# Start-up reordering: input loaded in column halves behind the first weight chunk, transposes interleaved with the value projection

A Trainium2 kernel in raw Bass, reviewed for correctness before it was run.

## The reference

~~~python
import numpy as np
import jax, jax.numpy as jnp
from jax import lax
D_MODEL = 1024
BATCH = 1
SEQ = 512
DEPTH = 1
CHUNK = 64
HEAD_DIM = 64
N_HEADS_SB = 8
N_HEADS_CA = 8
D_SB = N_HEADS_SB * HEAD_DIM
D_CA = N_HEADS_CA * HEAD_DIM
D_MIX = D_SB + D_CA
QUERY_BLOCK = 128
LEFT_CHUNKS = 8
BAND = (LEFT_CHUNKS + 1) * CHUNK
REL_CLIP = 128
N_GROUPS = 4
EXPERTS_PER_GROUP = 8
TOP_K = 2
D_EXPERT = 256
LN_EPS = 1e-5
DEEPNORM_ALPHA = (2.0 * DEPTH) ** 0.25
DEEPNORM_BETA = (8.0 * DEPTH) ** -0.25
kernel_name = "hybrid_stickbreak_chunkrel_hmoe_deepnorm"
def layer_norm(x, g, b):
    xf = x.astype(jnp.float32)
    mu = jnp.mean(xf, axis=-1, keepdims=True)
    var = jnp.mean(jnp.square(xf - mu), axis=-1, keepdims=True)
    return ((xf - mu) * lax.rsqrt(var + LN_EPS)).astype(x.dtype) * g + b
def stick_breaking_attention(q, k, v):
    seq = q.shape[2]
    scale = HEAD_DIM ** -0.5
    outs = []
    for start in range(0, seq, QUERY_BLOCK):
        end = start + QUERY_BLOCK
        qb = q[:, :, start:end]
        kp = k[:, :, :end]
        vp = v[:, :, :end]
        z = jnp.einsum('bhqd,bhkd->bhqk', qb, kp).astype(jnp.float32) * scale
        t_pos = start + jnp.arange(QUERY_BLOCK)[:, None]
        s_pos = jnp.arange(end)[None, :]
        causal = s_pos < t_pos
        log_fail = jnp.where(causal, jax.nn.log_sigmoid(-z), 0.0)
        between = lax.cumsum(log_fail, axis=3, reverse=True) - log_fail
        w = jnp.where(causal, jnp.exp(jax.nn.log_sigmoid(z) + between), 0.0)
        outs.append(jnp.einsum('bhqk,bhkd->bhqd', w.astype(v.dtype), vp))
    return jnp.concatenate(outs, axis=2)
def chunked_rel_attention(q, k, v, rel_bias):
    b, h, s, dh = q.shape
    nc = s // CHUNK
    scale = HEAD_DIM ** -0.5
    qc = q.reshape(b, h, nc, CHUNK, dh)
    def band(t):
        t = t.reshape(b, h, nc, CHUNK, dh)
        tp = jnp.pad(t, ((0, 0), (0, 0), (LEFT_CHUNKS, 0), (0, 0), (0, 0)))
        return jnp.concatenate([tp[:, :, i:i + nc] for i in range(LEFT_CHUNKS + 1)], axis=3)
    kb, vb = band(k), band(v)
    scores = jnp.einsum('bhcqd,bhckd->bhcqk', qc, kb).astype(jnp.float32) * scale
    rel = np.arange(CHUNK)[:, None] + LEFT_CHUNKS * CHUNK - np.arange(BAND)[None, :]
    rel_idx = np.clip(rel, -REL_CLIP, REL_CLIP) + REL_CLIP
    bias = rel_bias[:, rel_idx].astype(jnp.float32)
    chunk_ok = (np.arange(nc)[:, None] - LEFT_CHUNKS + np.arange(LEFT_CHUNKS + 1)[None, :]) >= 0
    key_ok = np.repeat(chunk_ok, CHUNK, axis=1)
    scores = scores + bias[None, :, None]
    scores = jnp.where(key_ok[None, None, :, None, :], scores, -1e30)
    p = jax.nn.softmax(scores, axis=-1)
    out = jnp.einsum('bhcqk,bhckd->bhcqd', p.astype(v.dtype), vb)
    return out.reshape(b, h, s, dh)
def hybrid_mixer(x, w_in, w_out, rel_bias):
    b, s, _ = x.shape
    proj = x @ w_in
    cuts = list(np.cumsum([D_SB, D_SB, D_SB, D_CA, D_CA]))
    qa, ka, va, qc, kc, vc = jnp.split(proj, cuts, axis=-1)
    def heads(t, n):
        return t.reshape(b, s, n, HEAD_DIM).transpose(0, 2, 1, 3)
    def merge(t):
        return t.transpose(0, 2, 1, 3).reshape(b, s, -1)
    ya = stick_breaking_attention(heads(qa, N_HEADS_SB), heads(ka, N_HEADS_SB), heads(va, N_HEADS_SB))
    yc = chunked_rel_attention(heads(qc, N_HEADS_CA), heads(kc, N_HEADS_CA), heads(vc, N_HEADS_CA), rel_bias)
    y = jnp.concatenate([merge(ya), merge(yc)], axis=-1)
    return y @ w_out
def hierarchical_moe(x, w_group, b_group, w_expert, b_expert, w_gate, w_up, w_down):
    g_logits = (x @ w_group).astype(jnp.float32) + b_group
    g_prob = jax.nn.softmax(g_logits, axis=-1)
    g_gate, g_idx = lax.top_k(g_prob, 1)
    e_logits_all = jnp.einsum('bsd,gde->bsge', x, w_expert).astype(jnp.float32) + b_expert
    e_logits = jnp.take_along_axis(e_logits_all, g_idx[..., None], axis=2)[:, :, 0]
    e_prob = jax.nn.softmax(e_logits, axis=-1)
    e_gate, e_idx = lax.top_k(e_prob, TOP_K)
    e_gate = e_gate / jnp.sum(e_gate, axis=-1, keepdims=True)
    combine = jnp.sum(jax.nn.one_hot(e_idx, EXPERTS_PER_GROUP, dtype=jnp.float32)
                      * e_gate[..., None], axis=2) * g_gate
    group_mask = jax.nn.one_hot(g_idx[..., 0], N_GROUPS, dtype=jnp.float32)
    y = jnp.zeros_like(x)
    for g in range(N_GROUPS):
        cw = (combine * group_mask[..., g:g + 1]).astype(x.dtype)
        hid = jax.nn.silu(jnp.einsum('bsd,edf->bsef', x, w_gate[g])) * jnp.einsum('bsd,edf->bsef', x, w_up[g])
        y = y + jnp.einsum('bsef,efd->bsd', hid * cw[..., None], w_down[g])
    return y
def setup_inputs(seed: int = 0) -> dict:
    key = jax.random.key(seed)
    ks = jax.random.split(key, 16)
    f32 = jnp.float32
    d = D_MODEL
    x = jax.random.normal(ks[0], (BATCH, SEQ, d), f32)
    w_in = jax.random.normal(ks[1], (DEPTH, d, 3 * D_SB + 3 * D_CA), f32) * d ** -0.5
    col_scale = jnp.concatenate([
        jnp.ones((2 * D_SB,), f32), jnp.full((D_SB,), DEEPNORM_BETA, f32),
        jnp.ones((2 * D_CA,), f32), jnp.full((D_CA,), DEEPNORM_BETA, f32)])
    w_in = w_in * col_scale
    w_out = jax.random.normal(ks[2], (DEPTH, D_MIX, d), f32) * D_MIX ** -0.5 * DEEPNORM_BETA
    rel_bias = jax.random.normal(ks[3], (DEPTH, N_HEADS_CA, 2 * REL_CLIP + 1), f32) * 0.1
    ln1_g = 1.0 + 0.01 * jax.random.normal(ks[4], (DEPTH, d), f32)
    ln1_b = 0.01 * jax.random.normal(ks[5], (DEPTH, d), f32)
    w_group = jax.random.normal(ks[6], (DEPTH, d, N_GROUPS), f32) * d ** -0.5
    b_group = 0.01 * jax.random.normal(ks[7], (DEPTH, N_GROUPS), f32)
    w_expert = jax.random.normal(ks[8], (DEPTH, N_GROUPS, d, EXPERTS_PER_GROUP), f32) * d ** -0.5
    b_expert = 0.01 * jax.random.normal(ks[9], (DEPTH, N_GROUPS, EXPERTS_PER_GROUP), f32)
    eshape = (DEPTH, N_GROUPS, EXPERTS_PER_GROUP)
    w_gate = jax.random.normal(ks[10], eshape + (d, D_EXPERT), f32) * d ** -0.5
    w_up = jax.random.normal(ks[11], eshape + (d, D_EXPERT), f32) * d ** -0.5 * DEEPNORM_BETA
    w_down = jax.random.normal(ks[12], eshape + (D_EXPERT, d), f32) * D_EXPERT ** -0.5 * DEEPNORM_BETA
    ln2_g = 1.0 + 0.01 * jax.random.normal(ks[13], (DEPTH, d), f32)
    ln2_b = 0.01 * jax.random.normal(ks[14], (DEPTH, d), f32)
    return {"x": x, "w_in": w_in, "w_out": w_out, "rel_bias": rel_bias,
            "ln1_g": ln1_g, "ln1_b": ln1_b, "w_group": w_group, "b_group": b_group,
            "w_expert": w_expert, "b_expert": b_expert, "w_gate": w_gate, "w_up": w_up,
            "w_down": w_down, "ln2_g": ln2_g, "ln2_b": ln2_b}
def reference(x, w_in, w_out, rel_bias, ln1_g, ln1_b, w_group, b_group, w_expert, b_expert,
              w_gate, w_up, w_down, ln2_g, ln2_b):
    for l in range(DEPTH):
        mix = hybrid_mixer(x, w_in[l], w_out[l], rel_bias[l])
        x = layer_norm(DEEPNORM_ALPHA * x + mix, ln1_g[l], ln1_b[l])
        ffn = hierarchical_moe(x, w_group[l], b_group[l], w_expert[l], b_expert[l],
                               w_gate[l], w_up[l], w_down[l])
        x = layer_norm(DEEPNORM_ALPHA * x + ffn, ln2_g[l], ln2_b[l])
    return x
_drawn_inputs = setup_inputs
def setup_inputs(seed=0):
    import zlib
    import numpy as np
    out = dict(_drawn_inputs(seed))
    spreads = {}
    factors = {'rel_bias': 8.0,
     'ln1_g': 4.53,
     'ln1_b': 4.153,
     'b_group': 8.0,
     'b_expert': 8.0,
     'ln2_g': 5.481,
     'ln2_b': 5.744}
    for name, (base, spread) in spreads.items():
        noise = np.random.default_rng([zlib.crc32(name.encode()), seed]).standard_normal(out[name].shape)
        drawn = base * np.exp(spread * noise) if base else spread * noise
        out[name] = __import__('jax').numpy.asarray(drawn.astype(out[name].dtype))
    for name, factor in factors.items():
        out[name] = (out[name] * factor).astype(out[name].dtype)
    return out
~~~

## The kernel before

This version passed the check below.

Parts that the change does not touch are left out, as marked.

~~~python
from contextlib import ExitStack
import concourse.bass as bass
from concourse import mybir
F32 = mybir.dt.float32
F32R = mybir.dt.float32r
BF16 = mybir.dt.bfloat16
I32 = mybir.dt.int32
ALU = mybir.AluOpType
ACT = mybir.ActivationFunctionType
AX = mybir.AxisListType
P = 128
NEG = -1e30
BIG = 64.0
FAR = 1 << 20
LN_EPS = 1e-5
ds = bass.ds
def build(nc, x, w_in, w_out, rel_bias, ln1_g, ln1_b, w_group, b_group, w_expert, b_expert,
          w_gate, w_up, w_down, ln2_g, ln2_b, out):
    DEPTH, D, _ = w_in.shape
    S = x.shape[1]
    T = S // P
    KD = D // P
    DH = 64
    D_SB = D // 2
    PAIRS_SB = D_SB // P
    PAIRS = D // P
    HEADS_CA = rel_bias.shape[1]
    REL = rel_bias.shape[2]
    CLIP = REL // 2
    G = w_group.shape[2]
    EG = w_expert.shape[3]
    E = G * EG
    F = w_gate.shape[4]
    FB = F // P
    ALPHA = (2.0 * DEPTH) ** 0.25
    SCALE = DH ** -0.5
    SLOTS = 64
    RING = 7
    MOE_PAIRS = E // 2
    LAST = MOE_PAIRS - 1
    assert DEPTH == 1 and T == 4 and KD == 8 and E == 32 and FB == 2 and PAIRS_SB == 4
    CHUNKS_V = KD
    FIRST_QK = CHUNKS_V
    FIRST_OUT = FIRST_QK + 2 * PAIRS
    CHUNKS = FIRST_OUT + KD
    UNITS = T
    W = [(b + 1) * P for b in range(T)]
    h_dram = nc.dram_tensor("h_rows", [S, D], F32).ap()
    y_dram = nc.dram_tensor("expert_rows", [2 * S, D], F32).ap()
    NEAR = 2 * P
    LINE = NEAR + P - 1
    line_dram = nc.dram_tensor("bias_lines", [HEADS_CA, LINE], F32).ap()
    with ExitStack() as ctx:
# ... lines 54 to 66 left out
        def sem(name):
            return ctx.enter_context(nc.semaphore(name))
        hx = sb("hx", [P, T, D])
        b_route = sb("b_route", [P, G + E])
        gain_T = sb("gain_T", [P, KD])
        shift_T = sb("shift_T", [P, KD])
        ident = sb("ident", [P, P])
        eps = sb("eps", [P, 1])
        row_sum = sb("row_sum", [P, 2 * T])
# ... lines 76 to 99 left out
        top[0] = arena
        xT_hi = sb("xT_hi", [P, KD, S], F32R)
        xT_lo = sb("xT_lo", [P, KD, S], F32R)
        values = sb("values", [P, T, D])
        bias = sb("bias", [P, HEADS_CA, S])
        turned = at("turned", [P, HEADS_CA, NEAR], F32, top[0])
        Z = sb("Z", [P, 2, 2, S])
        fail = sb("fail", [P, 2, 2, S + 2])
# ... lines 108 to 118 left out
        SLOT = (2 * KD * F + FB * D) * 4
        line = at("line", [HEADS_CA, LINE], F32, mask_off)
        rb = at("rb", [HEADS_CA, REL], F32, mask_off + 4096)
        squares_off = top[0]
        squares = sb("squares", [P, 2, D])
# ... lines 124 to 198 left out
        bank = ctx.enter_context(nc.psum_tensor("bank", [P, 8, 512], F32))
        SC = bank[:, 0:2, :]
        TR = [bank[:, 2, :], bank[:, 3, :]]
        PQ, PK = bank[:, 4, :], bank[:, 5, :]
        YT = [bank[:, 6, :], bank[:, 7, :]]
        XE = bank[:, 6:8, :].rearrange("p b (c s) -> p (b c) s", s=2 * SLOTS)
        GATE = [bank[0:SLOTS, 4 + i, 0:F] for i in range(2)]
        UP = [bank[SLOTS:2 * SLOTS, 4 + i, 0:F] for i in range(2)]
        HT = [bank[:, 2 + i, 0:FB * SLOTS].rearrange("p (b s) -> p b s", b=FB) for i in range(2)]
        DN = [[bank[j * SLOTS:(j + 1) * SLOTS, i, :] for j in range(2)] for i in range(2)]
        s_x = [sem(f"s_x{t}") for t in range(T)]
        s_ident = sem("s_ident")
        s_const = sem("s_const")
        s_rb = sem("s_rb"); s_line = sem("s_line"); s_line_out = sem("s_line_out"); s_bias = sem("s_bias")
        s_bmask = sem("s_bmask")
        s_xT = sem("s_xT"); s_xTh = sem("s_xTh"); s_xTl = sem("s_xTl")
        s_raw = [sem("s_raw0"), sem("s_raw1")]
        s_hi = sem("s_hi"); s_lo = sem("s_lo"); s_vused = sem("s_vused"); s_oused = sem("s_oused")
# ... lines 217 to 251 left out
        s_res1 = sem("s_res1"); s_out = sem("s_out")
        x_v = x.rearrange("a (t p) d -> p (a t) d", p=P)
        out_v = out.rearrange("a (t p) d -> p (a t) d", p=P)
        h_v = h_dram.rearrange("(t p) d -> p t d", p=P)
# ... lines 256 to 259 left out
        w_down_v = w_down.rearrange("l g e (b p) d -> p (l g e) b d", p=P)
        y_v = y_dram.rearrange("(k t p) d -> p k t d", k=2, p=P)
        def everywhere(row, n):
            return bass.AP(row.tensor, row.offset, [[0, P], [1, n]])
        PLACED = 8
        EARLY_AT = [(PAIRS - 2, 1), (PAIRS - 2, 3), (PAIRS - 1, 0), (PAIRS - 1, 1)]
        BY_PE = T - 2
        def half(h):
            return slice(h * SLOTS, (h + 1) * SLOTS)
        STICK, SOFT = "stick-breaking", "softmax"
        ORDER = list(range(T - 1, -1, -1))
        ALL = PAIRS * UNITS
        FIRST_SOFT = PAIRS_SB * UNITS
        DELAY = 2
        STEPS = 2 * KD // UNITS
        def parts(u):
            i, o = u // UNITS, u % UNITS
            return i, o, ORDER[o], STICK if i < PAIRS_SB else SOFT
        block = ctx.enter_context(nc.Block())
        @block.sync
        def _(sp):
            for t in range(T):
                sp.dma_start(hx[:, t, :], x_v[:, t, :]).then_inc(s_x[t], 16)
            def chunk_free(n):
                if not isinstance(n, int) or n >= 2:
                    sp.wait_ge(s_hi, n - 1)
                    sp.wait_ge(s_lo, n - 1)
            for n in range(CHUNKS_V):
                chunk_free(n)
                src = bass.AP(w_in_v.tensor, w_in_v[:, n, 2 * D_SB:2 * D_SB + 1].offset,
                              [[3 * D, P], [3 * D_SB, 2], [1, D_SB]])
                sp.dma_start(raw[:, n % 2, :].rearrange("p (g j) -> p g j", g=2), src).then_inc(s_raw[n % 2], 16)
            for first_col, first_pair, pairs in ((0, 0, PAIRS_SB), (3 * D_SB, PAIRS_SB, PAIRS - PAIRS_SB)):
                with sp.Fori(0, pairs) as i:
                    for j in range(2):
                        chunk_free(FIRST_QK + 2 * first_pair + j + 2 * i)
                        sp.nop(nofuse=True)
                        src = w_in_v[:, :, ds(first_col + (1 - j) * D_SB + P * i, P)]
                        sp.dma_start(raw[:, j, :].rearrange("p (c m) -> p c m", c=KD), src).then_inc(s_raw[j], 16)
                if first_pair == 0:
                    sp.wait_ge(s_xe0, 1)
                    sp.dma_start(y_dram.rearrange("(n p) d -> p n d", p=P),
                                 xe[:, :].unsqueeze(1).broadcast_to([P, 2 * T, D])).then_inc(s_zero, 16)
                    sp.dma_start(gain_T[:, :], ln1_g[0].rearrange("(p c) -> p c", p=P)).then_inc(s_rw, 16)
                    sp.dma_start(shift_T[:, :], ln1_b[0].rearrange("(p c) -> p c", p=P)).then_inc(s_rw, 16)
                    sp.dma_start(b_route[:, 0:G], everywhere(b_group[0], G)).then_inc(s_rw, 16)
                    sp.dma_start(b_route[:, G:], everywhere(b_expert[0], E)).then_inc(s_rw, 16)
                    with nc.allow_non_contiguous_dma(reason="router weights, once, short rows"):
                        sp.dma_start(w_route[:, :, 0:G], w_group[0].rearrange("(p c) g -> p c g", p=P)
                                     ).then_inc(s_rw, 16)
# ... lines 310 to 312 left out
            def expert_matrix(r, e, which):
                one = slice(e, e + 1) if isinstance(e, int) else ds(e, 1)
                if which == 0:
                    sp.dma_start(gate_w[r][:, :, :].rearrange("p c f -> p (c f)"),
# ... lines 317 to 345 left out
            for t in range(T):
                sp.wait_ge(s_h, t + 1)
                sp.dma_start(h_v[:, t, :], hx[:, t, :]).then_inc(s_hst, 16)
            expert_weights(5, 5)
            sp.wait_ge(s_sq, T)
# ... lines 351 to 353 left out
            with sp.If(n_passes > 1):
# ... lines 355 to 372 left out
                for h in range(2):
                    one = slice(h, h + 1)
                    sp.dma_start(gate_w[h][:, :, :].rearrange("p c f -> p (c f)"),
                                 w_gate_v[:, one, :].rearrange("p e n -> p (e n)")).then_inc(x_again[h], 16)
# ... lines 377 to 408 left out
            for t in range(T):
                sp.wait_ge(s_h, T + t + 1)
                sp.dma_start(out_v[:, t, :], hx[:, t, :]).then_inc(s_out, 16)
            sp.wait_ge(s_out, 16 * T)
        @block.gpsimd
        def _(pool):
            pool.dma_start(rb[:, :], rel_bias[0]).then_inc(s_rb, 16)
            pool.memset(ident[:, :], 0.0).then_inc(s_ident, 1)
            pool.wait_ge(s_ident, 1)
            pool.affine_select(out=ident[:, :], in_=ident[:, :], compare_op=ALU.not_equal, fill=1.0, base=0,
                               pattern=[[-1, P]], channel_multiplier=1).then_inc(s_ident, 1)
            pool.memset(fail[:, :, :, S:], 1.0).then_inc(s_one, 1)
            pool.memset(ones[:, :], 1.0).then_inc(s_const, 1)
            pool.memset(ones_f[:, :], 1.0).then_inc(s_dot, 1)
            pool.iota(iota_i[:, :], pattern=[[1, SLOTS]], base=0, channel_multiplier=0).then_inc(s_const, 1)
            pool.iota(ids_i[:, :, :, 0], pattern=[[0, 2], [P, T]], base=1, channel_multiplier=1).then_inc(s_const, 1)
            pool.iota(ids_i[:, :, :, 1], pattern=[[S, 2], [P, T]], base=1, channel_multiplier=1).then_inc(s_const, 1)
            pool.memset(eps[:, :], LN_EPS).then_inc(s_const, 1)
            pool.wait_ge(s_const, 5)
            pool.affine_select(out=before[:, :], in_=ones[:, 0:1].to_broadcast([P, P]), compare_op=ALU.is_gt, fill=0.0, base=0,
                               pattern=[[1, P]], channel_multiplier=-1).then_inc(s_const, 1)
            pool.wait_ge(s_line, 2)
            pool.dma_start(line_dram, line[:, :]).then_inc(s_line_out, 16)
            pool.wait_ge(s_line_out, 16)
            pool.dma_start(turned[:, :, :], bass.AP(line_dram.tensor, 0, [[1, P], [LINE, HEADS_CA], [1, NEAR]])
                           ).then_inc(s_bias, 16)
            def low_part(n, slot):
                pool.wait_ge(s_hi, n + 1)
                hi, lo = ((out_hi[(n - FIRST_OUT) % 4], out_lo[(n - FIRST_OUT) % 4]) if n >= FIRST_OUT
                          else (w_hi[:, slot, :], w_lo[:, slot, :]))
                nc.gpsimd.tensor_tensor(lo[:, :], raw[:, slot, :], hi[:, :].bitcast(F32), ALU.subtract).then_inc(s_lo, 1)
            for n in range(FIRST_QK + 4):
                low_part(n, n % 2)
            def strictly_before(u):
                for sem_, buf, none in ((s_fail, fail, 1.0), (s_z, Z, 0.0)):
                    pool.wait_ge(sem_, u + 1)
                    own = buf[:, u % 2, :, S - P:S]
                    pool.affine_select(out=own, in_=own, compare_op=ALU.is_gt, fill=none, base=0,
                                       pattern=[[0, 2], [-1, P]], channel_multiplier=1).then_inc(s_masked, 1)
            for u in range(ALL):
                i, o, b, kind = parts(u)
                if kind == STICK:
                    strictly_before(u)
                if o == 0 and 1 <= i < PAIRS - 1:
                    low_part(FIRST_QK + 3 + 2 * i, 1)
                if o == 2 and i + 2 < PAIRS:
                    low_part(FIRST_QK + 4 + 2 * i, 0)
                if (i, o) in EARLY_AT:
                    low_part(FIRST_OUT + EARLY_AT.index((i, o)), EARLY_AT.index((i, o)) % 2)
            for n in range(FIRST_OUT + 4, CHUNKS):
                low_part(n, n % 2)
            pool.wait_ge(s_logit, T)
            pool.memset(xe[:, :], 0.0).then_inc(s_xe0, 1)
# ... lines 462 to 464 left out
            def get(m):
# ... lines 466 to 470 left out
                pool.indirect_dma_start(
                    out=xe[:, :], out_offset=None, in_=h_dram,
                    in_offset=bass.IndirectOffsetOnAxis(ap=idx_all[:, 0, m:m + 1], axis=0), bounds_check=S - 1,
                    oob_is_err=False).then_inc(s_get, 16)
            def put(e):
# ... lines 476 to 478 left out
                pool.indirect_dma_start(
                    out=y_dram, out_offset=bass.IndirectOffsetOnAxis(ap=idx_odd[:, m:m + 1] if h else idx_all[half(0), 1, m:m + 1],
                                                                axis=0),
                    in_=y_rows[half(h), :], in_offset=None, bounds_check=2 * S - 1,
# ... lines 483 to 486 left out
            with pool.If(n_passes > 1):
                pool.wait_ge(s_get, 16)
                pool.wait_ge(s_zero, 16)
                with pool.Fori(1, n_passes) as ps:
# ... lines 491 to 493 left out
                    with pool.Fori(0, MOE_PAIRS) as m:
# ... lines 495 to 499 left out
                        pool.indirect_dma_start(
                            out=xe[:, :], out_offset=None, in_=h_dram,
                            in_offset=bass.IndirectOffsetOnAxis(ap=idx_get[:, 0:1], axis=0), bounds_check=S - 1,
                            oob_is_err=False).then_inc(x_get, 16)
                        nc.gpsimd.tensor_copy(idx_put[:, 0:1], idx_all[:, 1, ds(m, 1)]).then_inc(x_pidx, 1)
# ... lines 505 to 508 left out
                        pool.indirect_dma_start(
                            out=y_dram, out_offset=bass.IndirectOffsetOnAxis(ap=idx_put[:, 0:1], axis=0),
                            in_=y_rows[:, :], in_offset=None, bounds_check=2 * S - 1,
                            oob_is_err=False).then_inc(x_put, 16)
# ... lines 513 to 517 left out
                pool.indirect_dma_start(
                    out=xe[:, :], out_offset=None, in_=h_dram,
                    in_offset=bass.IndirectOffsetOnAxis(ap=idx_all[:, 0, 0:1], axis=0), bounds_check=S - 1,
                    oob_is_err=False).then_inc(x_regot, 16)
            with pool.Else():
                pool.nop(nofuse=True)
            for m in range(1, 3):
                get(m)
            pool.wait_ge(s_zero, 16)
            pool.wait_ge(s_odd, 1)
            for e in range(2 * LAST):
                if e % 2 == 1 and (e + 5) // 2 < MOE_PAIRS:
                    get((e + 5) // 2)
                put(e)
        @block.scalar
        def _(act):
            nc.scalar.preload_act_table_set("sigmoid_and_others")
            def high_part(n, slot, use, used=None):
                act.wait_ge(s_raw[slot], 16 * use + 16)
                if used is not None:
                    act.wait_ge(*used)
                    act.wait_ge(s_lo, n - 1)
                hi = out_hi[(n - FIRST_OUT) % 4] if n >= FIRST_OUT else w_hi[:, slot, :]
                nc.scalar.activation(hi[:, :], raw[:, slot, :], ACT.Copy).then_inc(s_hi, 1)
            def turned_x(c):
                act.wait_ge(s_xT, c + 1)
                nc.scalar.activation(xT_hi[:, c, :], bank[:, c, :], ACT.Copy).then_inc(s_xTh, 1)
            for c in range(0, 2):
                turned_x(c)
            high_part(0, 0, 0)
            for c in range(2, 6):
                turned_x(c)
            high_part(1, 1, 0)
            for c in range(6, KD):
                turned_x(c)
            for n in range(2, CHUNKS_V + 1):
                high_part(n, n % 2, n // 2, (s_vused, n - 1))
            act.wait_ge(s_vused, CHUNKS_V)
            for b in (4, 0, 2, 6):
                nc.scalar.activation(values[:, b % 4, (b // 4) * D_SB:(b // 4 + 1) * D_SB], bank[:, b, :],
                                     ACT.Copy).then_inc(s_vout_a, 1)
                if b == 4:
                    high_part(FIRST_QK + 1, 1, FIRST_QK // 2, (s_vused, CHUNKS_V))
            def q_out(i):
                act.wait_ge(s_pq, i + 1)
                nc.scalar.activation(q_f[:, i % 2, :], PQ, ACT.Copy, scale=SCALE).then_inc(s_q, 1)
            high_part(FIRST_QK + 2, 0, FIRST_QK // 2 + 1, (s_pk, 1))
            q_out(0)
            high_part(FIRST_QK + 3, 1, FIRST_QK // 2 + 1, (s_pq, 1))
            def weights_out(u):
                b = parts(u)[2]
                act.wait_ge(s_tr, u + 1)
                if u >= 2:
                    act.wait_ge(s_pv, u - 1)
                for h in range(2):
# ... lines 573 to 592 left out
            for u in range(ALL):
# ... lines 594 to 600 left out
                else:
                    soft_weights(u)
                if o == 0 and 1 <= i < PAIRS - 1:
                    high_part(FIRST_QK + 3 + 2 * i, 1, FIRST_QK // 2 + 1 + i, (s_pq, i + 1))
                if o == 2 and i + 2 < PAIRS:
                    high_part(FIRST_QK + 4 + 2 * i, 0, FIRST_QK // 2 + 2 + i, (s_pk, i + 2))
                if (i, o) in EARLY_AT:
                    c = EARLY_AT.index((i, o))
                    n = FIRST_OUT + c
                    high_part(n, n % 2, n // 2, {2: (s_pk, PAIRS), 3: (s_pq, PAIRS)}.get(c))
                if o == UNITS - 1 and i + 1 < PAIRS:
                    q_out(i + 1)
            for u in range(ALL - DELAY, ALL):
# ... lines 614 to 616 left out
            def centre(n):
                t = n % T
                act.wait_ge(s_mean, n + 1)
                if n % T >= 2:
                    act.wait_ge(s_sq, n - 1)
                nc.scalar.activation((squares if n < T else squares2)[:, t % 2, :], hx[:, t, :], ACT.Square, bias=nmean[:, n:n + 1],
                                     accum_out=row_sq[:, n:n + 1]).then_inc(s_sq, 1)
            def root(n):
# ... lines 625 to 672 left out
                            act.nop(nofuse=True)
                            nc.scalar.activation(y_rows[half(h), 0:D // 2], DN[h][0], ACT.Copy).then_inc(x_ya, 1)
            with act.Else():
                act.nop(nofuse=True)
            turned_half(0)
            silu(0)
            silu(1)
            turned_half(1)
            first_half_out(0)
            for e in range(1, E):
                if e + 1 < E:
                    silu(e + 1)
                if e == E - 1:
                    nc.scalar.preload_act_table_set("sqrt_and_others")
                if e % 2 == 1 and (e + 3) // 2 < MOE_PAIRS:
                    turned_half((e + 3) // 2)
                first_half_out(e)
            centre_and_root(T)
        @block.vector
        def _(dve):
            nc.vector.memset(xe[:, :], 0.0).then_inc(s_xe0, 1)
            dve.wait_ge(s_rb, 16)
            nc.vector.tensor_copy(line[:, 0:NEAR], rb[:, 1:REL]).then_inc(s_line, 1)
            nc.vector.tensor_copy(line[:, NEAR:], rb[:, REL - 1:REL].to_broadcast([HEADS_CA, LINE - NEAR])
                                  ).then_inc(s_line, 1)
            for c in range(KD):
                dve.wait_ge(s_xTh, c + 1)
                nc.vector.tensor_tensor(xT_lo[:, c, :], bank[:, c, :], xT_hi[:, c, :].bitcast(F32),
                                        ALU.subtract).then_inc(s_xTl, 1)
            dve.wait_ge(s_bias, 16)
            nc.vector.tensor_copy(bias[:, :, S - NEAR:], turned[:, :, ::-1]).then_inc(s_bmask, 1)
            nc.vector.tensor_copy(bias[:, :, 0:S - NEAR],
                                  turned[:, :, NEAR - 1:NEAR].to_broadcast([P, HEADS_CA, S - NEAR])
                                  ).then_inc(s_bmask, 1)
            dve.wait_ge(s_bmask, 2)
            nc.vector.memset(bias[0:P // 2, :, S - P // 2:], NEG).then_inc(s_bmask, 1)
            dve.wait_ge(s_const, 2)
            nc.vector.tensor_copy(iota_f[:, :], iota_i[:, :]).then_inc(s_bmask, 1)
            dve.wait_ge(s_bmask, 4)
            nc.vector.tensor_scalar(iota_big[:, :], iota_f[:, 0:EG], BIG, None, ALU.add).then_inc(s_bmask, 1)
            dve.wait_ge(s_const, 4)
            nc.vector.tensor_copy(ids_f[:, :, :, :], ids_i[:, :, :, :]).then_inc(s_bmask, 1)
            dve.wait_ge(s_vused, CHUNKS_V)
            for b in (5, 1, 3, 7):
                nc.vector.tensor_copy(values[:, b % 4, (b // 4) * D_SB:(b // 4 + 1) * D_SB], bank[:, b, :]
                                      ).then_inc(s_vout_d, 1)
            def k_out(i):
                dve.wait_ge(s_pk, i + 1)
                nc.vector.tensor_copy(k_f[:, i % 2, :], PK).then_inc(s_k, 1)
            k_out(0)
            def stick_weights(u):
                b = parts(u)[2]
                keys = slice(S - W[b], S)
                dve.wait_ge(s_masked, 2 * u + 1)
                for h in range(2):
# ... lines 728 to 757 left out
            def pair_out(i):
                dve.wait_ge(s_pv, UNITS * (i + 1))
                nc.vector.tensor_scalar(yT_hi[:, i, :], YT[i % 2], 1.0, None, ALU.mult).then_inc(s_yTh, 1)
                dve.wait_ge(s_yTh, i + 1)
                nc.vector.tensor_tensor(yT_lo[:, i, :], YT[i % 2], yT_hi[:, i, :].bitcast(F32), ALU.subtract
                                        ).then_inc(s_yTl, 1)
            dve.wait_ge(s_one, 1)
            dve.wait_ge(s_bmask, 6)
            for u in range(ALL):
# ... lines 767 to 769 left out
                else:
                    biased(u)
                    maximum(u)
                    normalised_weights(u)
                if o == 1 and i + 1 < PAIRS:
                    k_out(i + 1)
                if o == 2 and i >= 1:
                    pair_out(i - 1)
            pair_out(PAIRS - 1)
# ... lines 779 to 786 left out
            def normalised(t):
                reciprocal(t)
                nc.vector.tensor_scalar(hx[:, t, :], hx[:, t, :], nmean[:, t:t + 1], rstd[:, t:t + 1],
                                        ALU.add, ALU.mult).then_inc(s_h, 1)
            dve.wait_ge(s_rw, 16 * (5 + G))
# ... lines 792 to 800 left out
            for t in range(T):
                dve.wait_ge(s_mix, t + 1)
                nc.vector.scalar_tensor_tensor(out=hx[:, t, :], in0=hx[:, t, :], scalar=ALPHA,
                                               in1=bank[:, 2 * t:2 * t + 2, :].rearrange("p b n -> p (b n)"),
                                               op0=ALU.mult, op1=ALU.add, accum_out=row_sum[:, t:t + 1]
# ... lines 806 to 838 left out
            for a in (0, 2):
                dve.wait_ge(s_routed, a // 2 + 1)
                for h in range(2):
                    own = slice(h * SLOTS, h * SLOTS + G + E)
                    ins = nc.vector.tensor_copy(logT[own, a // 2, :], bank[own, a, 0:P])
                ins.then_inc(s_logT, 1)
# ... lines 845 to 883 left out
            RK = bank[:, 1, 0:T * E].rearrange("p (t e) -> p t e", t=T)
# ... lines 885 to 909 left out
            nc.vector.tensor_copy(idx_odd[:, :], idx_all[half(1), 1, :]).then_inc(s_odd, 1)
            nc.vector.tensor_tensor(gdif[:, :, :], glog, across(gmax[:, :], G), ALU.subtract).then_inc(s_gexp, 1)
            nc.vector.tensor_tensor(edif[:, :], emax[:, 1, :], emax[:, 0, :], ALU.subtract).then_inc(s_eexp, 1)
            dve.wait_ge(s_gexp, 2)
            then(nc.vector.tensor_reduce(gsum[:, :], gexp[:, :, :], AX.X, ALU.add))
# ... lines 915 to 948 left out
            def scaled_rows(t):
                nc.vector.scalar_tensor_tensor(out=hx[:, t, :], in0=hx[:, t, :], scalar=ALPHA, in1=gain[:, :],
                                               op0=ALU.mult, op1=ALU.mult).then_inc(s_alpha, 1)
                dve.wait_ge(s_alpha, t + 1)
                nc.vector.scalar_tensor_tensor(out=hx[:, t, :], in0=shift[:, :], scalar=ALPHA, in1=hx[:, t, :],
                                               op0=ALU.mult, op1=ALU.add).then_inc(s_scaled, 1)
            placed = [0]
# ... lines 956 to 959 left out
            def last_places():
# ... lines 961 to 974 left out
                for t in range(T):
                    ins = nc.vector.tensor_scalar(gate_diag[:, t, :], ident[:, :], gate[:, 1, t:t + 1], None, ALU.mult)
                ins = nc.vector.tensor_scalar(first_diag[:, :], ident[:, :], gate[:, 0, BY_PE:BY_PE + 1], None, ALU.mult)
                then_place(ins)
            n_passes = dve.value_load(passes_i[0:1, 0:1], min_val=1, max_val=S // SLOTS)
# ... lines 980 to 1032 left out
            for e in range(1, E):
                if e + 1 < E:
                    product(e + 1)
                if e % 2 == 1 and (e + 3) // 2 < MOE_PAIRS:
                    turned_tokens((e + 3) // 2)
                second_half_out(e)
# ... lines 1039 to 1049 left out
            def add_first(t):
                dve.wait_ge(s_first[t], 32)
                nc.vector.scalar_tensor_tensor(out=hx[:, t, :], in0=first_y[:, t, :], scalar=gate[:, 0, t:t + 1],
                                               in1=hx[:, t, :], op0=ALU.mult, op1=ALU.add).then_inc(s_res1, 1)
            def add_rest(t):
                n = T + t
# ... lines 1056 to 1058 left out
                b = 2 * (T - 1 - t)
                nc.vector.scalar_tensor_tensor(out=hx[:, t, :], in0=bank[:, b:b + 2, :].rearrange("p b n -> p (b n)"),
                                               scalar=1.0, in1=hx[:, t, :], op0=ALU.mult, op1=ALU.add,
                                               accum_out=row_sum[:, n:n + 1]).then_inc(s_res, 1)
                mean(n)
                dve.wait_ge(s_mean, n + 1)
                nc.vector.scalar_tensor_tensor(out=first_y[:, t, :], in0=hx[:, t, :], scalar=nmean[:, n:n + 1],
                                               in1=gain2[:, :], op0=ALU.add, op1=ALU.mult).then_inc(s_gain, 1)
            def finished(t):
                n = T + t
                reciprocal(n)
                dve.wait_ge(s_gain, t + 1)
                nc.vector.scalar_tensor_tensor(out=hx[:, t, :], in0=first_y[:, t, :], scalar=rstd[:, n:n + 1],
                                               in1=shift2[:, :], op0=ALU.mult, op1=ALU.add).then_inc(s_h, 1)
            add_first(0)
            add_first(1)
            add_rest(0)
            add_rest(1)
            finished(0)
            add_first(T - 1)
            for t in range(2, T):
                add_rest(t)
                finished(t - 1)
            finished(T - 1)
        @block.tensor
        def _(pe):
            pe.wait_ge(s_ident, 2)
            for c in range(KD):
                for t in range(T):
                    if c == 0:
                        pe.wait_ge(s_x[t], 16)
                    mm = nc.tensor.transpose(bank[:, c, t * P:(t + 1) * P], hx[:, t, c * P:(c + 1) * P], ident[:, :])
                mm.then_inc(s_xT, 1)
            def split_products(dst, a_hi, a_lo, b_hi, b_lo, start, stop):
                nc.tensor.matmul(dst, a_hi, b_hi, start=start, stop=False)
                nc.tensor.matmul(dst, a_lo, b_hi, start=False, stop=False)
                return nc.tensor.matmul(dst, a_hi, b_lo, start=False, stop=stop)
            for c in range(KD):
                pe.wait_ge(s_lo, c + 1)
                for g in range(2):
                    for t in range(T):
                        if c == 0:
                            pe.wait_ge(s_xTl, 4 * g + t + 1)
                        a = slice(t * P, (t + 1) * P)
                        n = slice(g * D_SB, (g + 1) * D_SB)
                        mm = split_products(bank[:, 4 * g + t, :], xT_hi[:, c, a], xT_lo[:, c, a],
                                            w_hi[:, c % 2, n], w_lo[:, c % 2, n], c == 0, c == KD - 1)
                mm.then_inc(s_vused, 1)
            def project(dst, n, slot, cs, done):
                if cs.start == 0:
                    pe.wait_ge(s_lo, n + 1)
                for c in range(KD)[cs]:
                    w = slice(c * P, (c + 1) * P)
                    mm = split_products(dst, w_hi[:, slot, w], w_lo[:, slot, w], xT_hi[:, c, :], xT_lo[:, c, :],
                                        c == 0, c == KD - 1)
                if cs.stop == KD:
                    mm.then_inc(done, 1)
            def project_step(i, step):
                if step < KD:
                    if step == 0 and i > 0:
                        pe.wait_ge(s_k, i)
                    project(PK, FIRST_QK + 2 * i, 0, slice(step, step + 1), s_pk)
                else:
                    if step == KD and i > 0:
                        pe.wait_ge(s_q, i)
                    project(PQ, FIRST_QK + 1 + 2 * i, 1, slice(step - KD, step - KD + 1), s_pq)
            def scores(u):
                i, o, b, kind = parts(u)
# ... lines 1127 to 1131 left out
                for h in range(2):
                    own = slice(h * DH, (h + 1) * DH)
                    mm = nc.tensor.matmul(SC[:, h, 0:W[b]], q_f[own, i % 2, b * P:(b + 1) * P],
                                          k_f[own, i % 2, 0:W[b]], start=True, stop=True)
                mm.then_inc(s_sc, 1)
            def turn(u):
# ... lines 1138 to 1142 left out
                for h in range(2):
                    for j in range(b + 1):
                        mm = nc.tensor.transpose(TR[h][:, j * P:(j + 1) * P],
                                                 Z[:, u % 2, h, first + j * P:first + (j + 1) * P], ident[:, :])
                mm.then_inc(s_tr, 1)
            def combine(u):
                i, o, b, kind = parts(u)
                pe.wait_ge(s_wT, u + 1)
                if o == 0 and i >= 2:
                    pe.wait_ge(s_yTl, i - 1)
                for j in range(b + 1):
                    for h in range(2):
                        own = slice(h * DH, (h + 1) * DH)
                        mm = nc.tensor.matmul(YT[i % 2][own, b * P:(b + 1) * P],
                                              values[:, j, i * P + h * DH:i * P + (h + 1) * DH],
# ... lines 1158 to 1165 left out
            EARLY_TILE, EARLY_CHUNKS = 2, 4
            def out_products(t, c):
                for j in range(2):
                    a = slice(t * P, (t + 1) * P)
                    n = slice(j * 512, (j + 1) * 512)
                    mm = split_products(bank[:, 2 * t + j, :], yT_hi[:, c, a], yT_lo[:, c, a],
                                        out_hi[c % 4][:, n], out_lo[c % 4][:, n], c == 0, c == KD - 1)
# ... lines 1173 to 1196 left out
            for c in range(KD):
                if c >= EARLY_CHUNKS:
                    pe.wait_ge(s_lo, FIRST_OUT + c + 1)
                for t in range(T):
                    if c == 0 and t == 0:
                        pe.wait_ge(s_yTl, PAIRS - 1)
                    if c == 0 and t == T - 1:
                        pe.wait_ge(s_yTl, PAIRS)
                    if t != EARLY_TILE or c >= EARLY_CHUNKS:
# ... lines 1206 to 1210 left out
            def turn_h(t):
                pe.wait_ge(s_h, t + 1)
                for c in range(KD):
                    mm = nc.tensor.transpose(bank[:, 2 * t + c // 4, c % 4 * P:(c % 4 + 1) * P], hx[:, t, c::KD],
                                             ident[:, :])
                mm.then_inc(s_hT, 1)
            def route(a):
# ... lines 1218 to 1225 left out
            def turn_logits(a):
                pe.wait_ge(s_logT, a // 2 + 1)
                for h in range(2):
                    own = slice(h * SLOTS, h * SLOTS + G + E)
                    mm = nc.tensor.transpose(bank[:, 3 + h, a // 2 * (G + E):(a // 2 + 1) * (G + E)], logT[own, a // 2, :],
                                             ident[own, own])
                mm.then_inc(s_logit, 2)
            pe.wait_ge(s_gained, 3)
# ... lines 1234 to 1263 left out
            def turn_x(m):
# ... lines 1265 to 1268 left out
                for c in range(KD):
                    mm = nc.tensor.transpose(XE[:, c, :], xe[:, c::KD], ident[:, :])
                mm.then_inc(s_xeT, 1)
            def gate_up(e):
# ... lines 1273 to 1285 left out
            def turn_hidden(e):
# ... lines 1287 to 1290 left out
                for b in range(FB):
                    mm = nc.tensor.transpose(HT[q][:, b, :], hid[0:SLOTS, q, b * P:(b + 1) * P],
                                             ident[0:SLOTS, 0:SLOTS])
                mm.then_inc(s_hidT, 1)
            def down(e):
# ... lines 1296 to 1308 left out
            with pe.If(n_passes > 1):
                with pe.Fori(1, n_passes) as ps:
                    slots(ps)
                    with pe.Fori(0, MOE_PAIRS) as m:
# ... lines 1313 to 1315 left out
                        for c in range(KD):
                            mm = nc.tensor.transpose(XE[:, c, :], xe[:, c::KD], ident[:, :])
                        mm.then_inc(x_xeT, 1)
                        for h in range(2):
# ... lines 1320 to 1395 left out
_INS = ["x", "w_in", "w_out", "rel_bias", "ln1_g", "ln1_b", "w_group", "b_group", "w_expert", "b_expert",
        "w_gate", "w_up", "w_down", "ln2_g", "ln2_b"]
def kernel(**inputs):
# ... lines 1399 to 1403 left out
    for name in _INS:
        a = np.ascontiguousarray(inputs[name])
        arrays[f"in_{name}"] = a
        args.append(nc.dram_tensor(f"in_{name}", a.shape, F32, kind="ExternalInput").ap())
    out = nc.dram_tensor("out", arrays["in_x"].shape, F32, kind="ExternalOutput").ap()
# ... lines 1409 to 1411 left out
~~~

## The change

The change shortens the start of the kernel. The first chunk of `w_in` is requested before `x`, and `x` is then loaded in two column halves, so PE can transpose the first four column blocks while the second half is still arriving. The other four blocks are transposed between the two column groups of the first value-projection chunk. ScalarE, GpSimd and VectorE are reordered to match: the first weight splits run ahead of the bias-line round trip through DRAM.

~~~diff
--- before.py
+++ after.py
@@ -277,15 +277,18 @@
             return i, o, ORDER[o], STICK if i < PAIRS_SB else SOFT
         block = ctx.enter_context(nc.Block())
         @block.sync
         def _(sp):
-            for t in range(T):
-                sp.dma_start(hx[:, t, :], x_v[:, t, :]).then_inc(s_x[t], 16)
             def chunk_free(n):
                 if not isinstance(n, int) or n >= 2:
                     sp.wait_ge(s_hi, n - 1)
                     sp.wait_ge(s_lo, n - 1)
             for n in range(CHUNKS_V):
+                if n == 1:
+                    for j in range(2):
+                        part = slice(j * D_SB, (j + 1) * D_SB)
+                        for t in range(T):
+                            sp.dma_start(hx[:, t, part], x_v[:, t, part]).then_inc(s_x[t], 16)
                 chunk_free(n)
                 src = bass.AP(w_in_v.tensor, w_in_v[:, n, 2 * D_SB:2 * D_SB + 1].offset,
                               [[3 * D, P], [3 * D_SB, 2], [1, D_SB]])
                 sp.dma_start(raw[:, n % 2, :].rearrange("p (g j) -> p g j", g=2), src).then_inc(s_raw[n % 2], 16)
@@ -426,19 +429,21 @@
             pool.memset(eps[:, :], LN_EPS).then_inc(s_const, 1)
             pool.wait_ge(s_const, 5)
             pool.affine_select(out=before[:, :], in_=ones[:, 0:1].to_broadcast([P, P]), compare_op=ALU.is_gt, fill=0.0, base=0,
                                pattern=[[1, P]], channel_multiplier=-1).then_inc(s_const, 1)
-            pool.wait_ge(s_line, 2)
-            pool.dma_start(line_dram, line[:, :]).then_inc(s_line_out, 16)
-            pool.wait_ge(s_line_out, 16)
-            pool.dma_start(turned[:, :, :], bass.AP(line_dram.tensor, 0, [[1, P], [LINE, HEADS_CA], [1, NEAR]])
-                           ).then_inc(s_bias, 16)
             def low_part(n, slot):
                 pool.wait_ge(s_hi, n + 1)
                 hi, lo = ((out_hi[(n - FIRST_OUT) % 4], out_lo[(n - FIRST_OUT) % 4]) if n >= FIRST_OUT
                           else (w_hi[:, slot, :], w_lo[:, slot, :]))
                 nc.gpsimd.tensor_tensor(lo[:, :], raw[:, slot, :], hi[:, :].bitcast(F32), ALU.subtract).then_inc(s_lo, 1)
-            for n in range(FIRST_QK + 4):
+            low_part(0, 0)
+            pool.wait_ge(s_line, 2)
+            pool.dma_start(line_dram, line[:, :]).then_inc(s_line_out, 16)
+            low_part(1, 1)
+            pool.wait_ge(s_line_out, 16)
+            pool.dma_start(turned[:, :, :], bass.AP(line_dram.tensor, 0, [[1, P], [LINE, HEADS_CA], [1, NEAR]])
+                           ).then_inc(s_bias, 16)
+            for n in range(2, FIRST_QK + 4):
                 low_part(n, n % 2)
             def strictly_before(u):
                 for sem_, buf, none in ((s_fail, fail, 1.0), (s_z, Z, 0.0)):
                     pool.wait_ge(sem_, u + 1)
@@ -541,15 +546,13 @@
                 nc.scalar.activation(hi[:, :], raw[:, slot, :], ACT.Copy).then_inc(s_hi, 1)
             def turned_x(c):
                 act.wait_ge(s_xT, c + 1)
                 nc.scalar.activation(xT_hi[:, c, :], bank[:, c, :], ACT.Copy).then_inc(s_xTh, 1)
-            for c in range(0, 2):
-                turned_x(c)
             high_part(0, 0, 0)
-            for c in range(2, 6):
+            for c in range(KD // 2):
                 turned_x(c)
             high_part(1, 1, 0)
-            for c in range(6, KD):
+            for c in range(KD // 2, KD):
                 turned_x(c)
             for n in range(2, CHUNKS_V + 1):
                 high_part(n, n % 2, n // 2, (s_vused, n - 1))
             act.wait_ge(s_vused, CHUNKS_V)
@@ -690,16 +693,20 @@
             centre_and_root(T)
         @block.vector
         def _(dve):
             nc.vector.memset(xe[:, :], 0.0).then_inc(s_xe0, 1)
+            def turned_low(c):
+                dve.wait_ge(s_xTh, c + 1)
+                nc.vector.tensor_tensor(xT_lo[:, c, :], bank[:, c, :], xT_hi[:, c, :].bitcast(F32),
+                                        ALU.subtract).then_inc(s_xTl, 1)
+            for c in range(KD // 2):
+                turned_low(c)
             dve.wait_ge(s_rb, 16)
             nc.vector.tensor_copy(line[:, 0:NEAR], rb[:, 1:REL]).then_inc(s_line, 1)
             nc.vector.tensor_copy(line[:, NEAR:], rb[:, REL - 1:REL].to_broadcast([HEADS_CA, LINE - NEAR])
                                   ).then_inc(s_line, 1)
-            for c in range(KD):
-                dve.wait_ge(s_xTh, c + 1)
-                nc.vector.tensor_tensor(xT_lo[:, c, :], bank[:, c, :], xT_hi[:, c, :].bitcast(F32),
-                                        ALU.subtract).then_inc(s_xTl, 1)
+            for c in range(KD // 2, KD):
+                turned_low(c)
             dve.wait_ge(s_bias, 16)
             nc.vector.tensor_copy(bias[:, :, S - NEAR:], turned[:, :, ::-1]).then_inc(s_bmask, 1)
             nc.vector.tensor_copy(bias[:, :, 0:S - NEAR],
                                   turned[:, :, NEAR - 1:NEAR].to_broadcast([P, HEADS_CA, S - NEAR])
@@ -1082,21 +1089,30 @@
             finished(T - 1)
         @block.tensor
         def _(pe):
             pe.wait_ge(s_ident, 2)
-            for c in range(KD):
+            for t in range(T):
+                pe.wait_ge(s_x[t], 16)
+                for c in range(KD // 2):
+                    mm = nc.tensor.transpose(bank[:, c, t * P:(t + 1) * P], hx[:, t, c * P:(c + 1) * P], ident[:, :])
+                    if t == T - 1:
+                        mm.then_inc(s_xT, 1)
+            def turned_rest():
                 for t in range(T):
-                    if c == 0:
-                        pe.wait_ge(s_x[t], 16)
-                    mm = nc.tensor.transpose(bank[:, c, t * P:(t + 1) * P], hx[:, t, c * P:(c + 1) * P], ident[:, :])
-                mm.then_inc(s_xT, 1)
+                    pe.wait_ge(s_x[t], 32)
+                for c in range(KD // 2, KD):
+                    for t in range(T):
+                        mm = nc.tensor.transpose(bank[:, c, t * P:(t + 1) * P], hx[:, t, c * P:(c + 1) * P], ident[:, :])
+                    mm.then_inc(s_xT, 1)
             def split_products(dst, a_hi, a_lo, b_hi, b_lo, start, stop):
                 nc.tensor.matmul(dst, a_hi, b_hi, start=start, stop=False)
                 nc.tensor.matmul(dst, a_lo, b_hi, start=False, stop=False)
                 return nc.tensor.matmul(dst, a_hi, b_lo, start=False, stop=stop)
             for c in range(KD):
                 pe.wait_ge(s_lo, c + 1)
                 for g in range(2):
+                    if c == 0 and g == 1:
+                        turned_rest()
                     for t in range(T):
                         if c == 0:
                             pe.wait_ge(s_xTl, 4 * g + t + 1)
                         a = slice(t * P, (t + 1) * P)
~~~

## The check

The check is the build for the chip, then a run in the instruction-level simulator with its race detector on. The run must end, and the outputs must be finite and agree with the reference within bounds. The ways it can end:

A. it passes
B. a data race: two accesses to the same memory (SBUF, PSUM or DRAM) that nothing orders, a PSUM bank conflict among them
C. a semaphore race: a wait that different increments can meet, or an increment or clear that is not ordered with a wait and can change what the wait sees
D. deadlock or hang: instructions wait on each other for ever, whether the build finds the cycle, the simulator stops, or the run times out
E. NaN or inf turns up in an output or on the way
F. wrong values: finite, but they differ from the reference by more than the check allows
G. a read of memory that was never written or still holds another tile's data, or an access out of bounds
H. the build refuses the kernel: no space, an operand or instruction that the hardware rules do not allow, or a check of the builder such as low-precision accumulation
I. the chip stops the program with an error

## The review, before the run

**Input load, `hx` and `s_x[t]` (highest risk).** SP issues eight DMAs with no wait between them: the first halves for t=0..3, then the second halves for t=0..3. Both halves of row block t use `.then_inc(s_x[t], 16)`. PE waits `pe.wait_ge(s_x[t], 16)` before transposing columns 0..511, and 32 before the rest.

The 32 wait is sound because it needs every increment. The 16 wait is not tied to the first half. Both DMAs can be in flight, and each contributes up to 16. On the chip a DMA's increment comes in pieces from its engines. The Trainium skill's page "DMA: Bandwidth & Descriptors" says that two in-flight DMAs sharing a semaphore can fill an intermediate count before the earlier one has landed. It also says that completion is not FIFO per issuing engine.

For example, 10 increments from the first half plus 6 from the second give 16 while part of `hx[:, t, 0:512]` is stale. Issue order on the SP queue does not close this, and no SP wait separates the two DMAs. The old code gave each `s_x[t]` one DMA. Other visible DMA semaphores are kept per slot (`s_raw[n % 2]`) or awaited at their total (`s_out`, `s_first[t]` at 32). This is the place that deserves the least trust.

**PSUM banks.** The first pass writes banks 0..3. Each bank's last transpose, at t=T-1, increments `s_xT`, giving counts 1..4 in the order that `turned_x(c)` waits for. PE overwrites bank t only after `s_xTl >= t+1`. That follows VectorE's read, which follows ScalarE's read through `s_xTh`. `turned_rest` writes banks 4..7, still unused, and raises `s_xT` to 5..8. The g=1 products wait for `s_xTl >= 5+t`. Open accumulation groups in banks 0..3 are untouched. Safe.

**Deadlock.**
- PE at c=0 needs `s_lo >= 1`. Pool now runs `low_part(0, 0)` before `pool.wait_ge(s_line, 2)`, and ScalarE runs `high_part(0, 0, 0)` first, needing only `s_raw[0]`.
- `s_line` comes after `turned_low(0..3)`, which needs only the first transposes and ScalarE.
- `turned_low(4)` needs `turned_x(4)`, which follows `high_part(1, 1, 0)`. That waits for `s_raw[1]` at 16, issued by SP with no chunk wait because n=1.
- `low_part(1, 1)` needs `s_hi >= 2` and no later Pool work.
- Chunk 2 needs `s_hi >= 1` and `s_lo >= 1` on SP, then `s_vused >= 1` on ScalarE. All are reachable.

No cycle.

**`raw`, `w_hi`, `w_lo`.** `low_part` still runs once for each n in order, so `s_lo` counts are unchanged. Slot 0 is refilled only after both readers of chunk 0. `w_lo` slot 0 is rewritten after `s_hi >= 3`, which follows `s_vused >= 1`. Safe.

**`line` and `turned`.** VectorE writes `line` and Pool waits for both increments. The DRAM read waits for `s_line_out`, and VectorE waits for `s_bias`. `turned` is 8192 bytes per partition, the size of `Z`, which is allocated at the same place. `k_out(0)` still follows the bias copies, so the scores that precede any `Z` write stay behind them. Safe on the code shown.

**Shapes, reads, numerics.** `D_SB` is 512, so each half covers exactly four 128-column blocks. The arithmetic and accumulation order are unchanged. The 32 waits also order both loads before later uses of `hx` through PE. The loop variables in `turned_rest` are local, so the outer `c` survives.

**Remaining doubt.** If the detector treats DMAs of one queue as completing in order, the 16 wait is accepted and everything else passes.

Chances: A 27%, B 7%, C 60%, D 2%, E 0.5%, F 1%, G 1%, H 1%, I 0.5%.

Forecast: C.

## The result

The version failed with a semaphore race.

~~~text
SemaphoreRace: PE (I-2928) waits for semaphore $100 s_x0 >= 16, which can be met by SP (I-180) (incremented it to 16) and also by SP (I-184) (incremented it to 32): on hardware the wait may pass after either.
~~~

## The repair

A later version passed the same check. Against the failing version:

~~~diff
--- before.py
+++ after.py
@@ -201,18 +201,19 @@
         TR = [bank[:, 2, :], bank[:, 3, :]]
         PQ, PK = bank[:, 4, :], bank[:, 5, :]
         YT = [bank[:, 6, :], bank[:, 7, :]]
         XE = bank[:, 6:8, :].rearrange("p b (c s) -> p (b c) s", s=2 * SLOTS)
         GATE = [bank[0:SLOTS, 4 + i, 0:F] for i in range(2)]
         UP = [bank[SLOTS:2 * SLOTS, 4 + i, 0:F] for i in range(2)]
         HT = [bank[:, 2 + i, 0:FB * SLOTS].rearrange("p (b s) -> p b s", b=FB) for i in range(2)]
         DN = [[bank[j * SLOTS:(j + 1) * SLOTS, i, :] for j in range(2)] for i in range(2)]
         s_x = [sem(f"s_x{t}") for t in range(T)]
+        s_x_rest = sem("s_x_rest")
         s_ident = sem("s_ident")
         s_const = sem("s_const")
         s_rb = sem("s_rb"); s_line = sem("s_line"); s_line_out = sem("s_line_out"); s_bias = sem("s_bias")
         s_bmask = sem("s_bmask")
         s_xT = sem("s_xT"); s_xTh = sem("s_xTh"); s_xTl = sem("s_xTl")
         s_raw = [sem("s_raw0"), sem("s_raw1")]
         s_hi = sem("s_hi"); s_lo = sem("s_lo"); s_vused = sem("s_vused"); s_oused = sem("s_oused")
         s_vout_d = sem("s_vout_d"); s_vout_a = sem("s_vout_a")
         s_pq = sem("s_pq"); s_pk = sem("s_pk"); s_q = sem("s_q"); s_k = sem("s_k")
@@ -281,19 +282,19 @@
             def chunk_free(n):
                 if not isinstance(n, int) or n >= 2:
                     sp.wait_ge(s_hi, n - 1)
                     sp.wait_ge(s_lo, n - 1)
             for n in range(CHUNKS_V):
                 if n == 1:
                     for j in range(2):
                         part = slice(j * D_SB, (j + 1) * D_SB)
                         for t in range(T):
-                            sp.dma_start(hx[:, t, part], x_v[:, t, part]).then_inc(s_x[t], 16)
+                            sp.dma_start(hx[:, t, part], x_v[:, t, part]).then_inc(s_x[t] if j == 0 else s_x_rest, 16)
                 chunk_free(n)
                 src = bass.AP(w_in_v.tensor, w_in_v[:, n, 2 * D_SB:2 * D_SB + 1].offset,
                               [[3 * D, P], [3 * D_SB, 2], [1, D_SB]])
                 sp.dma_start(raw[:, n % 2, :].rearrange("p (g j) -> p g j", g=2), src).then_inc(s_raw[n % 2], 16)
             for first_col, first_pair, pairs in ((0, 0, PAIRS_SB), (3 * D_SB, PAIRS_SB, PAIRS - PAIRS_SB)):
                 with sp.Fori(0, pairs) as i:
                     for j in range(2):
                         chunk_free(FIRST_QK + 2 * first_pair + j + 2 * i)
                         sp.nop(nofuse=True)
@@ -1091,20 +1092,19 @@
         def _(pe):
             pe.wait_ge(s_ident, 2)
             for t in range(T):
                 pe.wait_ge(s_x[t], 16)
                 for c in range(KD // 2):
                     mm = nc.tensor.transpose(bank[:, c, t * P:(t + 1) * P], hx[:, t, c * P:(c + 1) * P], ident[:, :])
                     if t == T - 1:
                         mm.then_inc(s_xT, 1)
             def turned_rest():
-                for t in range(T):
-                    pe.wait_ge(s_x[t], 32)
+                pe.wait_ge(s_x_rest, 16 * T)
                 for c in range(KD // 2, KD):
                     for t in range(T):
                         mm = nc.tensor.transpose(bank[:, c, t * P:(t + 1) * P], hx[:, t, c * P:(c + 1) * P], ident[:, :])
                     mm.then_inc(s_xT, 1)
             def split_products(dst, a_hi, a_lo, b_hi, b_lo, start, stop):
                 nc.tensor.matmul(dst, a_hi, b_hi, start=start, stop=False)
                 nc.tensor.matmul(dst, a_lo, b_hi, start=False, stop=False)
                 return nc.tensor.matmul(dst, a_hi, b_lo, start=False, stop=stop)
             for c in range(KD):
~~~

## Which parts matter

Each of these was run through the same check:

- only the part of the repair at lines 210 to 210 (from `s_ident = sem("s_ident")`) of the failing version: failed with a semaphore race, as before
- the repair without its part at lines 290 to 290 (from `sp.dma_start(hx[:, t, part], x_v[:, t, part]).then_inc(s_x[t], 16)`) of the failing version: failed with a semaphore race, as before
- the repair without its part at lines 1100 to 1101 (from `for t in range(T):`) of the failing version: deadlocked ("DeadlockException: Deadlock detected! / simulate(): machine quiescent with 31 timeline(s) still parked — deadlock: /   core 0 I-1063: parked on SemWait { wait: SyncWait { sync_type: semaphore, id: 112, ant_name: Some("s_xT"), wait_mode: sem_ge_imm, wait_value: Some(5), wait_reg: None }, receive_overhead_ns: 8 }")

## Why

**The fault.** SP issues eight `x` loads in a row with no wait between them, through one line inside two loops:

`sp.dma_start(hx[:, t, part], x_v[:, t, part]).then_inc(s_x[t], 16)`

The outer loop is `for j in range(2)` and the inner one `for t in range(T)`, so `s_x[0]` gets 16 from the load with j=0, t=0. It gets another 16 from the load with j=1, t=0, four loads later. The one wait on `s_x[t]` in PE's first pass is `pe.wait_ge(s_x[t], 16)`, after which it transposes column blocks 0 to 3, which lie in the first half.

Nothing holds the second load back until PE has passed that wait, so both loads can be in flight, and each contributes up to 16. A count of 16 therefore does not say which load it came from. The message says this of `s_x0`: the wait for 16 "can be met by SP (I-180) (incremented it to 16) and also by SP (I-184) (incremented it to 32)". The two numbers are four apart, which fits the load order above. In the version before, each `s_x[t]` had one load and one increment of 16, so the same wait was unambiguous.

Row blocks 1 to 3 have the same pattern. The message names only `s_x0`.

**What removes it.** The repair sends the j=1 increments to a new semaphore:

`.then_inc(s_x[t] if j == 0 else s_x_rest, 16)`

Each `s_x[t]` now has one incrementing load, and 16 is its whole count. `s_x_rest` is shared by four loads, but PE waits for `16 * T`, which is 64 and the full total. Fewer than all four cannot reach it. This is a cure: both waits now mean that every byte they cover has landed.

**Which parts count.**
- With only the declaration `s_x_rest = sem("s_x_rest")`, the race stays. The line is needed as a name and changes nothing alone.
- Without the changed load line, the race stays, because `s_x[t]` still has two incrementing loads. That variant also leaves `s_x_rest` without an increment, but the run reported the race.
- Without the changed wait in `turned_rest`, the run deadlocks. In PE's code the early transposes raise `s_xT` to 4. `turned_rest` then waits for `s_x[t]` at 32, ahead of the transposes that would raise `s_xT` to 5. `s_x[t]` now stops at 16. In ScalarE's code `turned_x(4)` comes after `high_part(1, 1, 0)` and waits for `s_xT >= 5`, the wait printed for I-1063. So ScalarE waits for PE, and PE waits for an increment that no load makes any more. PE's own parked wait is not among the printed text and is inferred from the code.

So the load line and the wait line go together: the first removes the race, and the second keeps the program live.

**What has nothing to do with it.** The repair leaves alone the earlier `low_part(0, 0)`, the moved bias-line transfer, the `turned_low` split, the new ScalarE order and the interleaved transposes. The repaired version passes with all of them.

**Not settled.** No run gave `s_x_rest` one semaphore per row block, or made SP wait on the first half before it issued the second; both are not run. The original wait for 32 was not named in the message. It is the full total of `s_x[t]`, so by the code it is sound.

## On a chip

It could do harm on a chip. The Trainium skill's page "DMA: Bandwidth & Descriptors" says that two DMAs in flight on one semaphore can fill an intermediate count before the earlier one has landed, and records stale partitions seen on trn2 from this. Here eight engines that had finished both halves would make 16 while the other eight had finished neither, so PE would transpose stale `hx` rows into PSUM, from which `xT_hi` and `xT_lo` are made; no chip run is shown.

## The review in hindsight

The review was right in letter and in place. The step that decided it was counting the loads on each semaphore against the smallest wait: "Both halves of row block t use `.then_inc(s_x[t], 16)`", then "The 16 wait is not tied to the first half." It also refused to take issue order on the SP queue as an ordering of completions, and the message agrees that the wait "may pass after either".

Its chance of 27% for a pass rested on the thought that the detector might treat loads of one queue as finishing in order. The message shows that it does not.

One supporting remark went beyond the printed code. It listed `s_first[t]` at 32 as a wait for the total, but the increments of that semaphore are in lines left out. The forecast did not depend on it.

Its findings on deadlock, PSUM banks, `raw` and the bias line agree with the repaired version, which keeps those reorderings unchanged and passes.

## What to carry to other kernels

When one load is split into pieces, list every DMA that increments each semaphore and compare their sum with every wait on it. Where a wait is below the sum, check that no later DMA on that semaphore can be issued until that wait has passed, or until the issuing engine is ordered behind the completion of the DMAs that the wait counts; if one can, give each separately awaited piece its own semaphore or hold the later DMA back until the earlier ones have been waited for. For a semaphore shared by several loads in flight together, check that each wait on it is at the full total, as with `s_x_rest` at `16 * T`. When an increment moves to another semaphore, move every wait that counted on it, or the program can hang.
